# A change to a kernel

A Trainium2 kernel in Tile. Each change is traced through the code before it is run; then its result is given, and at the end why.

## The inputs

From the reference program:

~~~python
D_MODEL = 1024
BATCH = 1
SEQ = 512
DEPTH = 1
N_HEADS = 8
HEAD_DIM = 64
D_ATT = N_HEADS * HEAD_DIM
IDX_HEADS = 8
IDX_DIM = 32
TOPK_MAX = 256
Q_BLOCK = 128
D_RNN = 1024
RNN_BLOCKS = 16
RNN_BW = D_RNN // RNN_BLOCKS
CONV_W = 4
LRU_C = 8.0
D_FF = 2816
EPS = 1e-6
SPLITS = (D_ATT, HEAD_DIM, HEAD_DIM, IDX_HEADS * IDX_DIM, IDX_DIM, IDX_HEADS,
          D_RNN, D_RNN, D_MODEL, D_MODEL)
N_IN = sum(SPLITS)
kernel_name = "hybrid_dsa_rglru_macaron"
_drawn_inputs = setup_inputs
def setup_inputs(seed: int = 0) -> dict:
    key = jax.random.key(seed)
    ks = jax.random.split(key, 24)
    f32 = jnp.float32
    def w(k, shape, fan_in):
        return jax.random.normal(k, shape, f32) * (fan_in ** -0.5)
    def gain(k, shape):
        return 1.0 + 0.01 * jax.random.normal(k, shape, f32)
    u = jax.random.uniform(ks[13], (DEPTH, D_RNN), f32, minval=0.9, maxval=0.999)
    a0 = u ** (1.0 / LRU_C)
    lam = jnp.log(a0) - jnp.log1p(-a0)
    return {
        "x": jax.random.normal(ks[0], (BATCH, SEQ, D_MODEL), f32),
        "ffn1_norm": gain(ks[1], (DEPTH, D_MODEL)),
        "ffn1_wg": w(ks[2], (DEPTH, D_MODEL, D_FF), D_MODEL),
        "ffn1_wu": w(ks[3], (DEPTH, D_MODEL, D_FF), D_MODEL),
        "ffn1_wd": w(ks[4], (DEPTH, D_FF, D_MODEL), D_FF),
        "mix_norm": gain(ks[5], (DEPTH, D_MODEL)),
        "w_in": w(ks[6], (DEPTH, D_MODEL, N_IN), D_MODEL),
        "conv_w": w(ks[7], (DEPTH, CONV_W, D_RNN), CONV_W),
        "conv_b": 0.01 * jax.random.normal(ks[8], (DEPTH, D_RNN), f32),
        "rg_wa": w(ks[9], (DEPTH, RNN_BLOCKS, RNN_BW, RNN_BW), RNN_BW),
        "rg_ba": 0.01 * jax.random.normal(ks[10], (DEPTH, D_RNN), f32),
        "rg_wx": w(ks[11], (DEPTH, RNN_BLOCKS, RNN_BW, RNN_BW), RNN_BW),
        "rg_bx": 0.01 * jax.random.normal(ks[12], (DEPTH, D_RNN), f32),
        "rg_lam": lam,
        "w_att_proj": w(ks[14], (DEPTH, D_ATT, D_MODEL), D_ATT),
        "w_rnn_proj": w(ks[15], (DEPTH, D_RNN, D_MODEL), D_RNN),
        "w_out": w(ks[16], (DEPTH, D_MODEL, D_MODEL), D_MODEL),
        "ffn2_norm": gain(ks[17], (DEPTH, D_MODEL)),
        "ffn2_wg": w(ks[18], (DEPTH, D_MODEL, D_FF), D_MODEL),
        "ffn2_wu": w(ks[19], (DEPTH, D_MODEL, D_FF), D_MODEL),
        "ffn2_wd": w(ks[20], (DEPTH, D_FF, D_MODEL), D_FF),
        "final_norm": gain(ks[21], (D_MODEL,)),
    }
def setup_inputs(seed=0):
    import zlib
    import numpy as np
    out = dict(_drawn_inputs(seed))
    spreads = {}
    factors = {'ffn1_norm': 8.0,
     'mix_norm': 7.183,
     'conv_b': 12.101,
     'rg_ba': 64.0,
     'rg_bx': 64.0,
     'ffn2_norm': 55.463,
     'final_norm': 30.109}
    for name, (base, spread) in spreads.items():
        noise = np.random.default_rng([zlib.crc32(name.encode()), seed]).standard_normal(out[name].shape)
        drawn = base * np.exp(spread * noise) if base else spread * noise
        out[name] = __import__('jax').numpy.asarray(drawn.astype(out[name].dtype))
    for name, factor in factors.items():
        out[name] = (out[name] * factor).astype(out[name].dtype)
    return out
~~~

## The kernel

This version passes the check below. Parts that the changes do not touch are left out, as marked.

~~~python
from contextlib import ExitStack
import numpy as np
import concourse.bass as bass
import concourse.tile as tile
from concourse import mybir
from concourse._compat import with_exitstack
from concourse.masks import make_identity
F32 = mybir.dt.float32
F32R = mybir.dt.float32r
AF = mybir.ActivationFunctionType
ALU = mybir.AluOpType
P = 128
S = 512
D = 1024
KD = D // P
DFF = 2816
KF = DFF // P
NH = 8
HD = 64
TOPK = 128
QB = 128
NQ = S // QB
EPS = 1e-6
NEG = -3.0e38
TAKEN = -3.4e38
SPLIT = -3.2e38
ENGINES = {mybir.EngineType.PE, mybir.EngineType.DVE, mybir.EngineType.Activation, mybir.EngineType.Pool, mybir.EngineType.SP}
EARLY, LATE, SLACK, HEADS = 0.3, 1.0, 1.5, 4
AHEAD, GATELAG = 5, 8.0
SLACKI = 2.5
GROUP = 2
AS = 3
SLOTS = 60
RAWS = 3
QLAG = 10.0
WARM = 8
HS = S // 2
LEAD = 4
PLAIN, PAIRS, TAIL = 6, 8, 3
DIRECT = 4
SUMS_FROM, SUMS_TO, SUMS_LEFT = 8, 60, 8
ORDER = """
i0 i1 k0 v0 e0 e1 q0 q1 x0 x1 x2 x3 g0 a0 x4 g1 g2 q2 q3 g3 r2 r3
x5 a1 x6 r4 g4 x7 a2 g5 g6 r5 r6 g7 a3 a4 a5 r7 a6 a7 R0 R1 R2 R3
R4 R5 R6 A0 A1 A2 A3 A4 A5 R7 A6 A7 O0 O1 O2 O3 O4 O5 O6 O7
"""
V_G1, V_GM, V_G2, V_GF = 0, 8, 16, 24
V_CW, V_CB, V_BA, V_BX, V_LAM = 32, 64, 72, 80, 88
NV = 96
class Plan:
    HOP = {"PE": 0.2, "DVE": 0.12, "ACT": 0.12, "POOL": 0.15, "SP": 0.0, "DMA": 0.0}
    SAME = 0.08
    def __init__(self):
        self.clear()
    def clear(self):
        self.time = dict.fromkeys(("PE", "DVE", "ACT", "POOL", "SP", "DMA"), 0.0)
        self.ready, self.read, self.writer, self.table = {}, {}, {}, None
        self.live = {}
    def seen(self, name, by):
        writer = self.writer.get(name)
        if writer is None:
            return -1.0
        return self.ready[name] + ((0.0 if by == "PE" else self.SAME) if writer == by else self.HOP[writer])
    def engine(self, which, engine):
        return Planned(self, which, engine)
    def add(self, which, cost, outs, ins):
        start = self.time[which]
        for i in ins:
            start = max(start, self.seen(i.name, which))
        for o in outs:
            start = max(start, self.ready.get(o.name, -1.0), self.read.get(o.name, -1.0))
        end = self.time[which] = start + cost
        for i in ins:
            self.read[i.name] = max(end, self.read.get(i.name, 0.0))
        for o in outs:
            self.ready[o.name], self.writer[o.name] = end, which
    def copy(self, out, src, by="SP"):
        size = int(np.prod(out.shape)) * 4
        self.add(by, 0.65, (), (src,))
        if out.shape[0] == P:
            for n in (self.ready, self.read):
                self.time[by] = max(self.time[by], n.get(out.name, 0.0))
        self.time["DMA"] = max(self.time["DMA"], self.time[by]) + size / 3.4e5
        self.writer[out.name] = "DMA"
        self.ready[out.name] = self.read[src.name] = self.time["DMA"] + (3.0 if out.shape[0] == P else QLAG)
    def take(self, tag, tile):
        self.live.setdefault(tag, {})[tile.name] = False
        return tile
    def drop(self, *tiles):
        for held in self.live.values():
            for t in tiles:
                if t.name in held:
                    held[t.name] = True
    def free(self, tag, bufs):
        held, now = self.live.setdefault(tag, {}), self.time["PE"]
        for n in [n for n, dropped in held.items() if dropped and self.read.get(n, 0.0) + 0.2 < now]:
            del held[n]
        return bufs - len(held)
class Planned:
    TABLES = {"Exp": "exp", "Tanh": "exp", "Silu": "silu", "Sqrt": "sqrt", "Sigmoid": "sigmoid"}
    def __init__(self, plan, which, engine):
        self.plan, self.which, self.engine = plan, which, engine
    def cost(self, name, aps, args, summed):
# ... lines 104 to 110 left out
        if self.which == "ACT":
            table = self.TABLES.get(next((a.name for a in args if isinstance(a, AF)), None))
            held = self.plan.table
            same = not table or table == held or (table == "exp" and "Tanh" in str(args) and held in ("sigmoid", "silu"))
            self.plan.table = held if same else table
            load = 0.0 if same else 1.3
# ... lines 117 to 119 left out
        if self.which == "DVE":
            fast = name in ("tensor_scalar", "tensor_copy") and all(bass.MemoryType.PSUM not in str(a.space) for a in aps)
            more = 0.06 * any(a.shape[-1] == 1 for a in aps[1:]) + 0.09 * (aps[0].shape[0] < P)
            if name == "max":
# ... lines 124 to 127 left out
    def dma_start(self, out, src, **kw):
        self.plan.copy(out, src, self.which)
        return self.engine.dma_start(out, src, **kw)
    def __getattr__(self, name):
        call = getattr(self.engine, name)
        def emit(*args, **kw):
            given = list(args) + list(kw.values())
            aps = [a for a in given if hasattr(a, "space")]
            outs = aps[:1] + ([kw["accum_out"]] if "accum_out" in kw else [])
            if name == "tensor_tensor_reduce":
                outs.append(args[-1])
            self.plan.add(self.which, self.cost(name, aps, given, "accum_out" in kw), outs, aps[1:])
            return call(*args, **kw)
        return emit
@with_exitstack
def hybrid_kernel(ctx, tc, xt, vec, w1u, w1d, wm, wki, wrg, watt, wrnn, wout, w2u, w2d, gf, out):
    nc = tc.nc
    plan = Plan()
    V, A = plan.engine("DVE", nc.vector), plan.engine("ACT", nc.scalar)
    G, T = plan.engine("POOL", nc.gpsimd), plan.engine("PE", nc.tensor)
    Q = plan.engine("SP", nc.sync)
    const = ctx.enter_context(tc.tile_pool(name="const", bufs=1))
    resid = ctx.enter_context(tc.tile_pool(name="resid", bufs=1))
    big = ctx.enter_context(tc.tile_pool(name="big", bufs=SLOTS))
    ptp = ctx.enter_context(tc.tile_pool(name="ptp", bufs=1))
    raw = ctx.enter_context(tc.tile_pool(name="raw", bufs=RAWS))
    wsp = ctx.enter_context(tc.tile_pool(name="wsp", bufs=3))
    tmp = ctx.enter_context(tc.tile_pool(name="tmp", bufs=4))
    patt = ctx.enter_context(tc.tile_pool(name="patt", bufs=3))
    small = ctx.enter_context(tc.tile_pool(name="small", bufs=4))
    psp = ctx.enter_context(tc.tile_pool(name="psp", bufs=4, space=bass.MemoryType.PSUM))
    scr = ctx.enter_context(tc.tile_pool(name="scr", bufs=1, space=bass.MemoryType.DRAM))
# ... lines 160 to 162 left out
    def nm(s):
        cnt[0] += 1
        return f"{s}_{cnt[0]}"
    def slot(dt=F32, name="s"):
        return plan.take("slot", big.tile([P, S], dt, tag="slot", name=nm(name)))
    def work(name="t", cols=S):
        return plan.take("tmp", tmp.tile([P, cols], F32, tag="tmp", name=nm(name)))
    def awork(name="a"):
        return patt.tile([P, S], F32, tag="att", name=nm(name))
    def psum(tag="mm"):
        return psp.tile([P, S], F32, tag=tag, name=nm(tag))
    def psaux():
        return psum("aux")
    vt = const.tile([P, NV], F32, name="vt")
    x = [resid.tile([P, S], F32, name=f"x{k}") for k in range(KD)]
    ident = const.tile([P, P], F32, name="ident")
    mean = const.tile([P, P], F32, name="mean")
    epst = const.tile([P, 1], F32, name="epst")
    acc = resid.tile([P, S], F32, name="acc")
    rstd = resid.tile([P, S], F32, name="rstd")
    def col(base, k):
        return vt[:, base + k:base + k + 1]
    WMAX = KD * P
    def wtiles(cols):
        r = raw.tile([P, WMAX], F32, tag="raw", name=nm("wr"))[:, :cols]
        h = wsp.tile([P, WMAX], F32R, tag="wh", name=nm("wh"))[:, :cols]
        l = wsp.tile([P, WMAX], F32R, tag="wl", name=nm("wl"))[:, :cols]
        return r, h, l
    def wsplit(r, h, l):
        A.activation(h, r, AF.Copy)
        V.tensor_sub(l, r, f(h))
    def wload(src, cols):
        r, h, l = wtiles(cols)
        Q.dma_start(r, src)
        wsplit(r, h, l)
        return h, l
    def mm3(ps, w, c, y, start, stop):
        h, l = w
        yh, yl = y
        T.matmul(ps, h[:, c], yh, start=start, stop=False)
        T.matmul(ps, h[:, c], yl, start=False, stop=False)
        T.matmul(ps, l[:, c], yh, start=False, stop=stop)
    def gemm(ps, w, ys, ks, first=True, last=True, m=P, since=0, upto=None):
        n = len(ks)
        for i, k in list(enumerate(ks))[since:upto]:
            mm3(ps, w, slice(i * m, (i + 1) * m), ys[k], first and i == 0, last and i == n - 1)
    def split(src, h, l):
        A.activation(h, src, AF.Copy)
        V.tensor_sub(l, src, f(h))
    def square(k, sq, E):
        if E is A:
            A.activation(sq, x[k], AF.Square)
        else:
            E.tensor_mul(sq, x[k], x[k])
    def norm_sum(k):
        if k == 0:
            square(k, acc, A)
        else:
            sq = work("sq")
            square(k, sq, A)
            V.tensor_add(acc, acc, sq)
            plan.drop(sq)
    def norm_tile(k, g, sums=True):
        if sums:
            norm_sum(k)
        yh, yl = slot(F32R, "yh"), slot(F32R, "yl")
        A.activation(yh, x[k], AF.Copy, scale=col(g, k))
        V.scalar_tensor_tensor(yl, x[k], col(g, k), f(yh), op0=ALU.mult, op1=ALU.subtract)
        return yh, yl
    def waits(which, *tiles, aux=0, att=0, slots=0, key=None, mm=0, tmps=0, late=LATE):
        return which, tiles, aux, att, slots, key, mm, tmps, late
    def norm_steps(*sums, blocks=range(NQ)):
        pc, n = psaux(), len(blocks)
        for i, a in enumerate(sums):
            if i:
                yield waits("PE", a)
            for j, b in enumerate(blocks):
                T.matmul(pc[:, j * QB:(j + 1) * QB], a[:, b * QB:(b + 1) * QB], mean, start=i + j == 0,
                         stop=i == len(sums) - 1 and j == n - 1)
        yield waits("ACT", pc)
        sd = small.tile([P, NQ], F32, tag="st", name=nm("sd"))[:, :n]
        A.activation(sd, pc.rearrange("p (b c) -> p b c", c=QB)[:, :n, 0], AF.Sqrt, bias=epst)
        yield waits("DVE", sd)
        rs = small.tile([P, NQ], F32, tag="m8", name=nm("rs"))[:, :n]
# ... lines 247 to 251 left out
        yield waits("ACT", pb)
        A.activation(rstd[:, blocks[0] * QB:(blocks[-1] + 1) * QB], pb, AF.Copy)
    def norm_rest(steps):
        for _ in steps:
            pass
    lo, hi = slice(0, HS), slice(HS, S)
    class Blocks:
        def __init__(self, a11, a12, a21, a22):
            self.a11, self.a12, self.a21, self.a22 = a11, a12, a21, a22
            self.s1, self.s2, self.s3, self.s4 = (scr.tile([P, S], F32, name=nm("scr")) for _ in range(4))
        def stages(self):
            plain, adds = nc.gpsimd.dma_start, lambda o, i: nc.gpsimd.dma_start(o, i, accum_op=ALU.add)
            return [
                [(nc.sync.dma_start, self.s1, self.a21), (nc.sync.dma_start, self.s3, self.a21)],
                [(adds, self.s1, self.a22), (adds, self.s3, self.a11)],
                [(plain, self.s2, self.s1)],
                [(adds, self.s2, self.a11)],
                [(plain, self.s4, self.s2)],
                [(adds, self.s4, self.a12)],
            ]
    def sums_in_turn(blocks):
        lists, groups = [b.stages() for b in blocks], []
        for n in range(len(lists) + 10):
            groups.append([t for u, l in enumerate(lists) if 0 <= n - u <= 10 and (n - u) % 2 == 0 for t in l[(n - u) // 2]])
        return groups
    def moving_operands(g):
        moving.update((n, []) for n in ("n11", "b21", "t2", "t1", "r", "q", "n22"))
        held = []
        for k in ("pth", "ptl"):
            t = ptp.tile([P, NQ * S], F32R, tag=k, name=nm("cm"))
            held.extend(t[:, i * S:(i + 1) * S] for i in range(NQ))
        def rounded(name, src, sign=1.0):
            o = held.pop(0) if len(held) else slot(F32R, "cm")
            moving[name].append(o)
            A.activation(o[:, lo], src, AF.Copy, scale=sign)
            return o, src
        def moved(name, src, soon=False):
            o, _ = rounded(name, src)
            if soon:
                V.tensor_sub(o[:, hi], src, f(o[:, lo]))
                return
            A.activation(o[:, hi], src, AF.Copy, scale=-1.0)
            G.dma_start(o[:, hi], src, accum_op=ALU.add)
        def negated(o, src):
            V.scalar_tensor_tensor(o[:, hi], src, -1.0, f(o[:, lo]), op0=ALU.mult, op1=ALU.subtract)
        for j in range(KD // 2):
            a, b = slot(F32, "ca"), slot(F32, "cb")
            if j % 2 == 0:
                rs, qs = awork("cr"), slot(F32, "cq")
            r, q = (t[:, (lo, hi)[j % 2]] for t in (rs, qs))
            for o, k in ((a, j), (b, j + KD // 2)):
                V.scalar_tensor_tensor(o, x[k], col(g, k), rstd, op0=ALU.mult, op1=ALU.mult)
            n11 = rounded("n11", a[:, lo], -1.0)
            n22 = rounded("n22", b[:, hi], -1.0)
            V.tensor_sub(r, a[:, hi], b[:, hi])
            V.tensor_sub(a[:, hi], a[:, hi], a[:, lo])
            moved("b21", b[:, lo])
            yield
            negated(*n11)
            V.tensor_sub(a[:, lo], b[:, hi], a[:, hi])
            V.tensor_sub(q, b[:, lo], a[:, lo])
            moved("t1", a[:, hi], j == KD // 2 - 1)
            moved("t2", a[:, lo], j == KD // 2 - 1)
            yield
            negated(*n22)
            moved("r", r)
            moved("q", q)
            yield
    def ffn_act(pg, pu):
        tg, tu = work("tg"), slot(F32, "h")
        V.tensor_mul(tg, pg, rstd)
        A.activation(tg, tg, AF.Silu)
        V.tensor_mul(tu, pu, rstd)
        V.tensor_mul(tu, tu, tg)
        return tu
    def weight_blocks(wu, n0):
        H = KD // 2 * P
        got = []
        for w in range(KF - n0 - DIRECT):
            u, v = (wu[n0 + DIRECT + w // 2 * 2 + i, w % 2] for i in range(2))
            got.append(Blocks(u[:, :H], u[:, H:], v[:, :H], v[:, H:]))
        return got
    class W:
        pass
    def ffn_up(y, wu, n0, hs, g, waiting=(), given=(), ahead=None, blocks=None):
        H = KD // 2 * P
        f0 = n0 + DIRECT
        count = KF - f0
        ws = [W() for _ in range(count)] if blocks else []
        for w, o in enumerate(ws):
            o.j = w % 2
        direct = [(n, j) for n in range(n0, f0) for j in range(2)]
        raws, split_, sums, gates = list(given), [], [], []
        def source(i):
            p, w = stream[i]
            b = blocks[w]
            return {1: b.a11, 2: b.a12, 3: b.s4, 4: b.a22, 5: b.s1, 6: b.s2, 7: b.s3}[p]
        def fetch():
            n = len(raws)
            if n < len(direct):
                r = raw.tile([P, WMAX], F32, tag="raw", name=nm("wr"))
                Q.dma_start(r, wu[direct[n]])
                raws.append(r)
            elif blocks and 2 * (n - len(direct)) < len(stream):
                r = raw.tile([P, WMAX], F32, tag="raw", name=nm("wr"))
                for i in range(2):
                    Q.dma_start(r[:, i * H:(i + 1) * H], source(2 * (n - len(direct)) + i))
                raws.append(r)
        def prepare_direct():
            r = raws[len(split_)]
            h, l = (wsp.tile([P, WMAX], F32R, tag=t, name=nm(t)) for t in ("wh", "wl"))
            split_.append((h, l))
            A.activation(h, r, AF.Copy)
            yield
            V.tensor_sub(l, r, f(h))
# ... lines 367 to 379 left out
        def together(*steps):
            steps = list(steps)
            while steps:
                for i in list(steps):
                    try:
                        next(i)
                    except StopIteration:
                        steps.remove(i)
        def load(w):
            o = W()
            n, o.j = f0 + w // 2 * 2, w % 2
            o.first = n
            o.x = raw.tile([P, WMAX], F32, tag="raw", name=nm("wr"))
            o.s1, o.s3, o.a22 = (slot(F32, t) for t in ("s1", "s3", "a22"))
            u, v = wu[n, o.j], wu[n + 1, o.j]
            Q.dma_start(o.x, u)
            Q.dma_start(o.s1, v[:, :H])
            Q.dma_start(o.s3, v[:, :H])
            Q.dma_start(o.a22, v[:, H:])
            ws.append(o)
            yield
            G.dma_start(o.s1, v[:, H:], accum_op=ALU.add)
            G.dma_start(o.s3, u[:, :H], accum_op=ALU.add)
        stream = []
# ... lines 404 to 409 left out
        def add_weights(i):
            p, w = stream[i] if i < len(stream) else (0, 0)
            o = ws[w]
            if p == 6:
                o.s2 = slot(F32, "s2")
                V.tensor_add(o.s2, o.s1, o.x[:, :H])
            if p == 3:
                o.s4 = slot(F32, "s4")
                V.tensor_add(o.s4, o.s2, o.x[:, H:])
        def prepare(i):
            if blocks:
                if i % 2 == 0:
                    units.append([wsp.tile([P, WMAX], F32R, tag=t, name=nm(t)) for t in ("wh", "wl")])
# ... lines 423 to 431 left out
            if i % 2 == 0:
                units.append([wsp.tile([P, WMAX], F32R, tag=t, name=nm(t)) for t in ("wh", "wl")])
# ... lines 434 to 458 left out
        def joined(o, t):
            V.tensor_add(o, t[:, lo], t[:, hi])
# ... lines 461 to 501 left out
        def wide_step(i):
# ... lines 503 to 505 left out
            if done:
                p, o, first = done[0], ws[done[1]], ws[done[1] - 1]
                copies(p, o)
                if p in (2, 3):
                    reads(p, o, first)
            if i + LEAD < len(stream):
                prepare(i + LEAD)
            if done and p not in (2, 3):
                reads(p, o, first)
            for t in ready:
                A.activation(t, t, AF.Silu)
        def results(i):
            p, w = stream[i]
            o = ws[w]
            if p == 1:
# ... lines 521 to 547 left out
        with tc.manual_schedule(engines=ENGINES):
# ... lines 549 to 551 left out
            operands, norm = moving_operands(g), norm_steps(acc)
            for d, (n, j) in enumerate(direct):
                sums.append(psum(("aux", "mm")[n % 2]))
                if d == 1:
                    norm_rest(norm)
                    hs.extend(ffn_act(*p) for p in waiting)
                gemm(sums[d], split_[d], y, range(KD), last=False, upto=KD // 2)
                steps = [results_direct(d - 1)] if d else []
                if d + 2 < len(direct):
# ... lines 561 to 566 left out
                if d == 0:
                    for _ in range(3):
                        next(norm)
                if blocks:
                    pass
                elif d in (4, 6):
                    load_ = load(len(ws))
                if d >= 4 and not blocks:
                    next(load_, None)
                if d > 1:
                    next(operands, None)
                gemm(sums[d], split_[d], y, range(KD), first=False, since=KD // 2)
                if d > 1:
                    next(operands, None)
            for _ in operands:
                pass
            for i in range(len(stream)):
                products(i)
                if not i:
                    together(results_direct(len(direct) - 1))
                if blocks:
                    wide_step(i)
                elif i:
                    results(i - 1)
                if i + LEAD < len(stream):
                    if not blocks:
                        prepare(i + LEAD)
                elif not ahead or i + LEAD - len(stream) < PLAIN - f0:
                    halve(hs, f0 + i + LEAD - len(stream))
                if ahead:
                    ahead(i - len(stream))
                if i % 14 == 12 and i // 14 < f0:
                    halve(hs, i // 14)
                if blocks:
                    if i % 14 == 3:
                        next_sums()
                    continue
                if i % 7 == 1 and len(ws) < count:
                    load_ = load(len(ws))
                next(load_, None)
            if blocks:
                wide_step(len(stream))
            else:
                results(len(stream) - 1)
    def halve(hs, n):
        if type(hs[n]) is not tuple:
            hh, hl = slot(F32R, "hh"), slot(F32R, "hl")
            split(hs[n], hh, hl)
            hs[n] = hh, hl
    class Down:
        pass
    def down_blocks(wd):
        part = lambda b, j: wd[b * (PAIRS // 2) + j // 2][:, j % 2 * S:(j % 2 + 1) * S]
        return [Blocks(*(part(b, j) for b in range(4))) for j in range(PAIRS)]
    def block_down(hs, wd, sums, blocks=None):
        d = Down()
# ... lines 623 to 626 left out
        steps += [(7, j) for j in range(PAIRS)] + [("D", 1, k) for k in (4, 5)] + [(4, j) for j in range(PAIRS)]
        index = {s: i for i, s in enumerate(steps)}
        tasks = {}
        def task(i, *fs):
            tasks.setdefault(i, []).extend(fs)
        def block(b, j):
            i, half = b * (PAIRS // 2) + j // 2, j % 2 * S
            return wd[i][:, half:half + S]
        units, turned, ra, raws, s3, ones = {}, {}, {}, {}, {}, {}
        def source(i):
            if steps[i][0] == "D":
                _, h, k = steps[i]
                return wd[2 * PAIRS + h * (PLAIN // 2) + k // 2][:, k % 2 * S:(k % 2 + 1) * S]
            p, j = steps[i]
            b = blocks[j]
            return {1: b.a11, 2: b.a12, 3: b.s4, 4: b.a22, 5: b.s1, 6: b.s2, 7: b.s3}[p]
        def load_pair(i):
            raws[i] = raw.tile([P, WMAX], F32, tag="raw", name=nm("wr"))
            for n in range(2):
                Q.dma_start(raws[i][:, n * S:(n + 1) * S], source(i + n))
        def split_pair(i):
            units[i // 2] = [wsp.tile([P, WMAX], F32R, tag=t, name=nm(t)) for t in ("wh", "wl")]
            wsplit(raws.pop(i), *units[i // 2])
        def fetch(key, i):
            def load():
                raws[key] = raw.tile([P, WMAX], F32, tag="raw", name=nm("wr"))
                Q.dma_start(raws[key], wd[i])
            return load
        def unit(i, src):
            def split_():
                if i % 2 == 0:
                    units[i // 2] = [wsp.tile([P, WMAX], F32R, tag=t, name=nm(t)) for t in ("wh", "wl")]
                wsplit(src(), *(t[:, i % 2 * S:(i % 2 + 1) * S] for t in units[i // 2]))
            return split_
        a = lambda j: hs[PLAIN + 2 * j]
        b = lambda j: hs[PLAIN + 2 * j + 1]
        def differences(j):
            def subs():
                if j % 2 == 0:
                    ra[j // 2] = slot(F32, "cr")
                V.tensor_sub(ra[j // 2][:, (lo, hi)[j % 2]], a(j)[:, hi], b(j)[:, hi])
                V.tensor_sub(a(j)[:, hi], a(j)[:, hi], a(j)[:, lo])
            return subs
        SRC = {1: lambda j: a(j)[:, lo], 5: lambda j: a(j)[:, hi], 6: lambda j: a(j)[:, lo], 3: lambda j: b(j)[:, hi],
               7: lambda j: ra[j // 2][:, (lo, hi)[j % 2]], 4: lambda j: a(j)[:, lo], 2: lambda j: b(j)[:, lo]}
        def operand(p, j, soon):
            def make():
                o, src = slot(F32R, "cm"), SRC[p](j)
                turned[p, j] = o
                sign = -1.0 if p in (1, 3) else 1.0
                A.activation(o[:, lo], src, AF.Copy, scale=sign)
                if sign < 0:
                    V.scalar_tensor_tensor(o[:, hi], src, -1.0, f(o[:, lo]), op0=ALU.mult, op1=ALU.subtract)
                elif soon:
                    V.tensor_sub(o[:, hi], src, f(o[:, lo]))
                else:
                    A.activation(o[:, hi], src, AF.Copy, scale=-1.0)
                    G.dma_start(o[:, hi], src, accum_op=ALU.add)
            return make
        def moved_operand(i, p, j):
            if p == 1:
                task(j, differences(j))
            before = {1: 6, 6: 6, 7: i - j - 1, 4: i - index[3, j]}.get(p, 5)
            if p == 6:
                task(i - before - 1, lambda j=j: V.tensor_sub(a(j)[:, lo], b(j)[:, hi], a(j)[:, hi]))
            if p == 4:
                task(i - before - 1, lambda j=j: V.tensor_sub(a(j)[:, lo], b(j)[:, lo], a(j)[:, lo]))
            task(i - before, operand(p, j, p != 4))
        used = []
        assert len(steps) % 2 == 0
        for i, st in enumerate(steps):
# ... lines 698 to 718 left out
            elif p == 7:
                src = lambda j=j: s3[j]
            else:
                src = lambda j=j: sums[j]
            if p == 5:
                def base(j=j):
                    Q.dma_start(sums[j], block(2, j))
                def add(j=j):
                    G.dma_start(sums[j], block(3, j), accum_op=ALU.add)
                task(3 * j // 2 + 2, base)
                task(3 * j // 2 + 4, add)
            if p == 7:
                def base(j=j):
                    s3[j] = slot(F32, "s3")
                    Q.dma_start(s3[j], block(2, j))
                def add(j=j):
                    G.dma_start(s3[j], block(0, j), accum_op=ALU.add)
                task(i - 27, base)
                task(i - 25, add)
            if p == 6:
                def one(j=j):
                    ones[j] = work("a1")
                    Q.dma_start(ones[j], block(0, j))
                def second(j=j):
                    V.tensor_add(sums[j], sums[j], ones[j])
# ... lines 744 to 746 left out
                def fourth(j=j):
                    G.dma_start(sums[j], block(1, j), accum_op=ALU.add)
# ... lines 749 to 751 left out
        used.sort()
        for n, (first, last, key, i) in enumerate(used):
            at = first - 5
            if n >= RAWS:
# ... lines 756 to 758 left out
        def tasks_at(i):
            for t in tasks.pop(i, ()):
                t()
        d.steps, d.index, d.tasks, d.tasks_at, d.units, d.turned = steps, index, tasks, tasks_at, units, turned
        return d
    ADDS = {1: [(0, 0, -1)], 5: [(1, 1, 1)], 6: [(1, 0, -1)], 3: [(1, 0, -1)], 7: [(1, 1, 1)], 2: [(0, 0, 1)], 4: [(0, 1, 1)]}
    CHAIN = {6: 1, 7: 1, 4: 1, 3: 5}
# ... lines 766 to 771 left out
    WS = [wtiles(KD * P) for _ in range(3)]
    WP = [psum() for _ in range(3)]
# ... lines 774 to 776 left out
    CH = 2
    for k in range(KD):
        if k:
            Q.dma_start(x[k], xt[k])
        if k % CH == 0:
            c = slice(k * P, (k + CH) * P)
            for i in range(3):
                (nc.scalar if i and not k else Q).dma_start(WS[i][0][:, c], wsrc[i][:, c])
    warm = small.tile([P, 1], F32, tag="st", name="warm")
    A.activation(warm, epst, AF.Silu)
    AH = [ptp.tile([P, NQ * S], F32, tag=k, name=nm("ahead")) for k in ("pth", "ptl")]
    AH = [t[:, i * WMAX:(i + 1) * WMAX] for t in AH for i in range(2)]
    for r, src in zip(AH, (w1u[1, 1], w1u[2, 0], w1u[2, 1], w1u[3, 0])):
        Q.dma_start(r, src)
    def given(r):
        h, l = (wsp.tile([P, WMAX], F32R, tag=t, name=nm(t)) for t in ("wh", "wl"))
        wsplit(r, h, l)
        return h, l
    y = []
    for k in range(KD):
        y.append(norm_tile(k, V_G1, False))
        if k % CH == 0:
            c = slice(k * P, (k + CH) * P)
            for r, h, l in WS:
                wsplit(r[:, c], h[:, c], l[:, c])
        for i in range(3):
            mm3(WP[i], WS[i][1:], slice(k * P, (k + 1) * P), y[k], k == 0, k == KD - 1)
    pu, w = psum(), given(AH[0])
    for k in range(KD):
        norm_sum(k)
    gemm(pu, w, y, range(KD))
    hs = []
    sums = []
    d1 = block_down(hs, w1d, sums)
    ffn_up(y, w1u, 2, hs, V_G1, ((WP[0], WP[1]), (WP[2], pu)), AH[1:], d1.tasks_at)
    BLOCKS2U = weight_blocks(w2u, 0)
    BLOCKS2D = down_blocks(w2d)
    sum_groups, sums_done = sums_in_turn(BLOCKS2U + BLOCKS2D), [0]
    def next_sums():
        if sums_done[0] < len(sum_groups):
            for move, o, s_ in sum_groups[sums_done[0]]:
                move(o, s_)
            sums_done[0] += 1
    cc = const.tile([P, 8], F32, name="cc")
    hb = vt[:, V_BX:V_BX + 8]
    def decay():
        zt = slot(F32, "zt")
        z, e, s_, s2 = (zt[:, 8 * i:8 * i + 8] for i in range(4))
        lam = vt[:, V_LAM:V_LAM + 8]
        A.activation(z, lam, AF.Abs)
        A.activation(e, z, AF.Exp, scale=-1.0)
        yield
        V.tensor_scalar(z, e, 2.0, None, op0=ALU.add)
        V.reciprocal(z, z)
        V.tensor_mul(s_, e, z)
        V.tensor_mul(s2, s_, s_)
        V.memset(cc, 1.0 / 17)
        for d in (15, 13, 11, 9, 7, 5, 3, 1):
# ... lines 835 to 837 left out
        yield
        V.tensor_mul(cc, cc, s_)
        V.tensor_scalar(z, lam, -1.0, 0.0, op0=ALU.mult, op1=ALU.max)
        V.scalar_tensor_tensor(cc, cc, 2.0, z, op0=ALU.mult, op1=ALU.add)
# ... lines 842 to 849 left out
    def columns(job):
        return 4 if job[0] == "A" else KD, 40 if job[0] == "k" else P
    def mixer_fetch():
        if len(mixer_raws) < len(jobs):
            job = jobs[len(mixer_raws)]
            n, m = columns(job)
            r = raw.tile([P, WMAX], F32, tag="raw", name=nm("wr"))
            Q.dma_start(r[:, :n * m], kinds[job[0]](int(job[1:])))
            mixer_raws.append(r)
    def mixer_begin():
        if len(mixer_begun) < len(jobs):
            n, m = columns(jobs[len(mixer_begun)])
            r = mixer_raws[len(mixer_begun)]
            h, l = (wsp.tile([P, WMAX], F32R, tag=t, name=nm(t)) for t in ("wh", "wl"))
            if m == P:
                A.activation(h[:, :n * P], r[:, :n * P], AF.Copy)
            else:
                v = lambda t, w: t[:, :n * w].rearrange("p (k c) -> p k c", c=w)
                rv, hv = v(r, m), v(h, P)
                A.activation(hv[:, :, 0:m], rv, AF.Copy)
                A.activation(hv[:, :, m:64], rv[:, :, 0:64 - m], AF.Copy)
            mixer_begun.append((r, h, l))
    def mixer_prepare():
        if len(mixer_ws) < len(mixer_begun):
            n, m = columns(jobs[len(mixer_ws)])
            r, h, l = mixer_begun[len(mixer_ws)]
            if m == P:
                V.tensor_sub(l[:, :n * P], r[:, :n * P], f(h[:, :n * P]))
            else:
                v = lambda t, w: t[:, :n * w].rearrange("p (k c) -> p k c", c=w)
                rv, hv = v(r, m), v(h, P)
                V.tensor_sub(hv[:, :, 64:64 + m], rv, f(hv[:, :, 0:m]))
            mixer_ws.append((h, l))
    y, banks1 = [], {}
    steps, index, last = d1.steps, d1.index, len(d1.steps) - TAIL
    def chain1(p, m):
        key = CHAIN.get(p, p), m // 2
        if key not in banks1:
            banks1[key] = psum("aux" if p == 2 else "mm")
        return banks1[key][:, (lo, hi)[m % 2]]
    def products1(i, ms=range(KD // 2)):
        h, l = (t[:, i % 2 * S:(i % 2 + 1) * S] for t in d1.units[i // 2])
        if steps[i][0] == "D":
            _, half, k = steps[i]
            hh, hl = hs[k]
            for m in ms:
                if k == 0:
                    banks1["D", half, m] = psum("aux")
                c, o = slice(m * P, (m + 1) * P), banks1["D", half, m]
                T.matmul(o, h[:, c], hh, start=k == 0, stop=False)
                T.matmul(o, h[:, c], hl, start=False, stop=False)
# ... lines 901 to 904 left out
        for m in ms:
            starts = p in (1, 2, 5) and j == 0 and m % 2 == 0
            o, c, opens = chain1(p, m), slice(m * P, (m + 1) * P), dict(skip_group_check=True)
            T.matmul(o, h[:, c], t[:, lo], start=starts, stop=False, **opens)
            T.matmul(o, h[:, c], t[:, hi], start=False, stop=False, **opens)
            T.matmul(o, l[:, c], t[:, lo], start=False, stop=j == PAIRS - 1, **opens)
    def result1(p, m, s_, half, sign):
        r = x[half * KD // 2 + m][:, (lo, hi)[s_]]
        V.scalar_tensor_tensor(r, chain1(p, m), 0.5 * sign, r, op0=ALU.mult, op1=ALU.add)
    def results1(i):
        st = steps[i]
        if st[0] == "D":
            if st[2] == PLAIN - 1:
                for m in range(KD // 2):
                    r = x[st[1] * KD // 2 + m]
                    V.scalar_tensor_tensor(r, banks1["D", st[1], m], 0.5, r, op0=ALU.mult, op1=ALU.add)
        elif st[1] == PAIRS - 1:
            for a in ADDS[st[0]]:
                for m in range(KD // 2):
                    result1(st[0], m, *a)
    def norm_round(k, c):
        if c == hi:
            y.append((slot(F32R, "yh"), slot(F32R, "yl")))
        sq = work("sq")
        A.activation(sq[:, c], x[k][:, c], AF.Square)
        A.activation(y[k][0][:, c], x[k][:, c], AF.Copy, scale=col(V_GM, k))
        yield
        V.scalar_tensor_tensor(y[k][1][:, c], x[k][:, c], col(V_GM, k), f(y[k][0][:, c]), op0=ALU.mult, op1=ALU.subtract)
        V.tensor_add(acc[:, c], acc[:, c], sq[:, c])
# ... lines 934 to 945 left out
    with tc.manual_schedule(engines=ENGINES):
# ... lines 947 to 949 left out
        for i in range(last):
            if i == 0:
                for k in ("pth", "ptl"):
                    t = ptp.tile([P, NQ * S], F32, tag=k, name=nm("sm"))
# ... lines 954 to 990 left out
    plan.live = {}
# ... lines 992 to 995 left out
    def aux():
        return plan.take("aux", psaux())
    def main():
        return plan.take("mm", psum())
    def att(name):
        return plan.take("att", awork(name))
# ... lines 1002 to 1004 left out
        which, tiles, na, nt, ns, key, nm, nw, late = item[0]
# ... lines 1006 to 1017 left out
    def advance(items, item):
        try:
            item[0] = next(item[1])
            return True
        except StopIteration:
            items.remove(item)
            return False
# ... lines 1025 to 1077 left out
    def top_keys():
        for _ in range(1, NQ):
# ... lines 1080 to 1084 left out
            for r in range(TOPK // 8):
                m8 = small.tile([P, 8], F32, tag="m8", name=nm("m8"))
# ... lines 1087 to 1092 left out
    def head(qb, half, j, out, before):
# ... lines 1094 to 1098 left out
        KH, KL = KV
# ... lines 1100 to 1106 left out
        st = small.tile([P, 4], F32, tag="st", name=nm("st"))
# ... lines 1108 to 1128 left out
        if not out:
            out["n"] = 0
            for k in ("pth", "ptl"):
                out[k] = ptp.tile([P, NQ * S], F32R, tag=k, name=nm(k)).rearrange("p (b c) -> p b c", c=S)
        pth, ptl = out["pth"], out["ptl"]
        c = slice(j * QB, (j + 1) * QB)
        p3 = pt[:, :nk].rearrange("p (b c) -> p b c", c=QB)
        A.activation(pth[:, :qb + 1, c], p3, AF.Copy)
# ... lines 1137 to 1144 left out
        for b in range(qb + 1):
            T.matmul(po, vvv[:, b, :], pth[:, b, :], start=b == 0, stop=False)
            T.matmul(po, vvv[:, b, :], ptl[:, b, :], start=False, stop=b == qb)
        if qb == NQ - 1 and half:
            plan.drop(VV[0])
        yield waits("ACT", po, att=1)
# ... lines 1151 to 1162 left out
    def tick():
        for item in list(follow):
            while due(item) and advance(follow, item):
                pass
        moved = True
        while moved:
            moved = False
            heads = sum(i[2] for i in active)
            if todo and ready >= {"QS", "index"} and todo[0][0] in AM and heads < HEADS:
                qb, half, j = todo.pop(0)
                n = qb * 2 + half - 1
# ... lines 1174 to 1178 left out
    def idle():
        plan.time["PE"] += 3 * S / 2.4e3
        idles.append(1)
        assert len(idles) < 500, [(i[0], i[1]) for i in follow + active]
        tick()
    idles = []
    lasts, starts_ = {}, {}
    def run_jobs():
# ... lines 1187 to 1189 left out
        for i, job in enumerate(jobs):
            ys, then = uses[job[0]](int(job[1:]))
            n, m = columns(job)
            follow.extend([None, start()] for start in starts_.get(i, ()))
            while plan.free("mm", 4) < 1:
                idle()
            ps = main()
            for k in range(n):
                if m == P:
                    mm3(ps, ws[i], slice(k * P, (k + 1) * P), ys[k], k == 0, k == n - 1)
                else:
                    if k:
                        T.matmul(ps[:m, :], ws[i][0][:, k * P:k * P + m], ys[k][1], start=False, stop=False)
                    T.matmul(ps[:64 + m, :], ws[i][0][:, k * P:k * P + 64 + m], ys[k][0], start=k == 0, stop=k == n - 1)
                    if not k:
                        T.matmul(ps[:m, :], ws[i][0][:, k * P:k * P + m], ys[k][1], start=False, stop=False)
                if k == 1:
                    mixer_begin()
                if k == 2:
                    n_sums = (len(sum_groups) - SUMS_LEFT) * (i - SUMS_FROM) // (SUMS_TO - SUMS_FROM)
                    while sums_done[0] < min(n_sums, len(sum_groups) - SUMS_LEFT):
                        next_sums()
                if k == 3:
                    mixer_prepare()
                    mixer_fetch()
                if k == n - 1:
                    ws[i] = None
                    for pair in lasts.get(i, ()):
                        plan.drop(*pair)
                    follow.append([waits("DVE", ps), then(ps)])
                tick()
        while follow:
            idle()
    wi = const.tile([P, NQ * 8], F32, name="wi")
    KI = slot(F32R, "KI")
    QI = []
    for k in ("pth", "ptl"):
        q = ptp.tile([P, NQ * S], F32R, tag=k, name=nm("QI"))
        QI.extend(q[:, j * S:(j + 1) * S] for j in range(4))
    KV, VV, QS = [], [], []
    gates, ATT, rnn, hrec, RN, SGR, SGA, M, MS, y2 = [], [], [], [], [], [], [], [], [], []
    YN = []
# ... lines 1232 to 1250 left out
    def index_query(t):
        def then(ps):
# ... lines 1253 to 1262 left out
            for j in range(4):
                q = QI[4 * t + j]
                for g, src in enumerate((qh, ql, qh, ql)):
                    yield waits("PE", src)
                    Q.dma_start(f(q[32 * g:32 * g + 32, :]), f(src[32 * j:32 * j + 32, :]))
# ... lines 1268 to 1286 left out
    def key_value(ps):
# ... lines 1288 to 1292 left out
        KH, KL = slot(F32R, "KH"), slot(F32R, "KL")
# ... lines 1294 to 1296 left out
        for b in range(NQ):
            T.transpose(pv[:, b * 64:(b + 1) * 64], kv[64:128, b * QB:(b + 1) * QB], ident[64:128, 64:128])
        for o in (slice(0, 64), slice(64, 128)):
            A.activation(KH[o, :], kv[0:64, :], AF.Copy)
        yield waits("ACT", pv)
# ... lines 1302 to 1390 left out
    GK, GC = (2 / np.pi) ** 0.5, 0.044715
# ... lines 1392 to 1423 left out
        def then(ps):
            yield waits("DVE" if early else "ACT", ps, slots=1, **({"key": "norm"} if early else {}))
            sg = slot(F32, "sg")
            SG.append(sg)
            if early:
                V.tensor_mul(sg, ps, rstd)
                yield waits("ACT", sg)
                A.activation(sg, sg, AF.Tanh, scale=0.5)
            else:
                A.activation(sg, ps, AF.Tanh, scale=0.5)
            plan.drop(ps)
        return then
    def merge_rnn(ps):
        m = SGR.pop(0)
        yield waits("DVE", m)
        V.scalar_tensor_tensor(m, m, 1.0, ps, op0=ALU.add, op1=ALU.mult)
        plan.drop(ps)
        M.append(m)
        if len(M) == KD:
            for r in RN:
                plan.drop(*r)
# ... lines 1445 to 1459 left out
    def output(t):
        def then(ps):
            V.scalar_tensor_tensor(x[t], ps, 0.5, x[t], op0=ALU.mult, op1=ALU.add)
            plan.drop(ps)
            yield waits("ACT", x[t], slots=2, tmps=1)
            y2.append(norm_tile(t, V_G2))
        return then
    class Late:
        def __init__(self, got):
            self.got = got
        def __getitem__(self, k):
            while len(self.got()) <= k:
                idle()
            return self.got()[k]
    AT = []
    def split_attention():
        while active or todo:
            yield waits("SP")
        for at in ATT:
            yield waits("ACT", at, slots=2)
            h, l = slot(F32R, "ath"), slot(F32R, "atl")
            A.activation(h, at, AF.Copy)
            yield waits("DVE", h)
            V.tensor_sub(l, at, f(h))
            plan.drop(at)
            AT.append((h, l))
# ... lines 1486 to 1507 left out
    with tc.manual_schedule(engines=ENGINES):
# ... lines 1509 to 1513 left out
    def turn(k):
        if k == 0:
            for t in ("pth", "ptl"):
                xr.append(ptp.tile([P, NQ * S], F32, tag=t, name=nm("xr")).rearrange("p (m c) -> p m c", m=2))
        ps = psum("mm")
        for m in range(NQ):
            T.transpose(ps[:, m * QB:(m + 1) * QB], x[k][:, m * QB:(m + 1) * QB], ident)
        for h in range(2):
            A.activation(xr[h][:, :, k * P:(k + 1) * P], ps[:, h * HS:(h + 1) * HS].rearrange("p (m c) -> p m c", m=2), AF.Copy)
    banks = {}
    def chain(p, m):
        key = CHAIN.get(p, p), m
        if key not in banks:
            banks[key] = psum("aux" if p == 2 else "mm")
        return banks[key]
# ... lines 1529 to 1549 left out
    def rows(m, half):
        return xr[m // 2][:, m % 2, half * S:(half + 1) * S]
# ... lines 1552 to 1566 left out
    def gains():
        for half in range(2):
            gb.append(slot(F32, "gb"))
            Q.dma_start(gb[-1], gf[half * S:(half + 1) * S].partition_broadcast(P))
    st_ = lambda name, tag: small.tile([P, 4], F32, tag=tag, name=nm(name))
    def squares(m, half, ss, E=A):
        sq, r = work("sq"), rows(m, half)
        if E is A:
            A.activation(sq, r, AF.Square, accum_out=ss)
        else:
            V.tensor_tensor_reduce(sq, r, r, 1.0, 0.0, ALU.mult, ALU.add, ss)
    norms = {}
    def norm_first(m, half):
        ss = norms[m] = st_("ss", "st")
        squares(m, half, ss[:, 0:1])
        V.tensor_scalar(ss[:, 1:2], ss[:, 0:1], 1.0 / D, EPS, op0=ALU.mult, op1=ALU.add)
    def norm_second(m, half):
        squares(m, half, norms[m][:, 2:3])
        norm_root(m)
    def norm_root(m):
        ss = norms[m]
        A.activation(ss[:, 3:4], ss[:, 2:3], AF.Sqrt, scale=1.0 / D, bias=ss[:, 1:2])
        rs = norms[m] = st_("rs", "m8")
        V.reciprocal(rs[:, 0:1], ss[:, 3:4])
    def weighted(m):
        r = rows(m, 0)
        V.tensor_mul(r, r, gb[0])
    def scaled(m, E=Q):
        rs, o = norms[m][:, 0:1], [slot(F32, "o") for _ in range(2)]
        A.activation(o[0], rows(m, 0), AF.Copy, scale=rs)
        E.dma_start(out[m * QB:(m + 1) * QB, :S], o[0])
        V.scalar_tensor_tensor(o[1], rows(m, 1), rs, gb[1], op0=ALU.mult, op1=ALU.mult)
        Q.dma_start(out[m * QB:(m + 1) * QB, S:], o[1])
# ... lines 1600 to 1611 left out
    with tc.manual_schedule(engines=ENGINES):
# ... lines 1613 to 1639 left out
def _tiles(w, kt, m=P):
    k, n = w.shape
    return w.reshape(kt, P, n // m, m).transpose(2, 1, 0, 3).reshape(n // m, P, kt * m)
def _cols(v):
    return v.reshape(-1, KD, P).transpose(2, 0, 1).reshape(P, -1)
def _layout(i):
    def blocks(d):
        t = d[0].reshape(KF, P, 2, S)
        pairs = t[PLAIN:].reshape(PAIRS // 2, 2, 2, P, 2, S).transpose(4, 2, 0, 3, 1, 5).reshape(2 * PAIRS, P, 2 * S)
        plain = t[:PLAIN].reshape(PLAIN // 2, 2, P, 2, S).transpose(3, 0, 2, 1, 4).reshape(PLAIN, P, 2 * S)
        return np.concatenate([pairs, plain])
# ... lines 1651 to 1675 left out
def kernel(**inputs):
    import concourse.bacc as bacc
    from concourse.bass_utils import run_bass_kernel_spmd as run
    arrays = {k: np.ascontiguousarray(v) for k, v in _layout({k: np.asarray(v) for k, v in inputs.items()}).items()}
    nc = bacc.Bacc("TRN2", target_bir_lowering=False, num_devices=1)
    args = [nc.dram_tensor(k, v.shape, mybir.dt.from_np(v.dtype), kind="ExternalInput").ap() for k, v in arrays.items()]
    args.append(nc.dram_tensor("out", (S, D), F32, kind="ExternalOutput").ap())
    with tile.TileContext(nc) as tc:
        hybrid_kernel(tc, *args)
    r = run(nc, [arrays], core_ids=[0])
    return r.results[0]["out"][None]
~~~

## The check

Each version is built for the chip and then run in the instruction-level simulator with its race detector on. The run must end, and the outputs must be finite and agree with the reference within bounds. A version can fail by a data race, a semaphore race, a deadlock, NaN or inf, wrong values, a read of memory that it has not written, or a refusal by the build. The simulator fills memory that was never written with NaN and refuses most reads of bytes that still belong to an earlier tile. Tile gives a tile its slot at its first write; tiles of one tag take their slots in the order in which the code first writes them, while other ready work may be reordered; a deadlock over slots is found when the kernel is built.

## Change 1, to the kernel above

~~~diff
--- before.py
+++ after.py
@@ -26,7 +26,7 @@
 SPLIT = -3.2e38
 ENGINES = {mybir.EngineType.PE, mybir.EngineType.DVE, mybir.EngineType.Activation, mybir.EngineType.Pool, mybir.EngineType.SP}
 EARLY, LATE, SLACK, HEADS = 0.3, 1.0, 1.5, 4
-AHEAD, GATELAG = 5, 8.0
+AHEAD, GATELAG = 8, 12.0
 SLACKI = 2.5
 GROUP = 2
 AS = 3
@@ -38,11 +38,11 @@
 LEAD = 4
 PLAIN, PAIRS, TAIL = 6, 8, 3
 DIRECT = 4
-SUMS_FROM, SUMS_TO, SUMS_LEFT = 8, 60, 8
+SUMS_FROM, SUMS_TO, SUMS_PART = 7, 60, 0.78
 ORDER = """
 i0 i1 k0 v0 e0 e1 q0 q1 x0 x1 x2 x3 g0 a0 x4 g1 g2 q2 q3 g3 r2 r3
 x5 a1 x6 r4 g4 x7 a2 g5 g6 r5 r6 g7 a3 a4 a5 r7 a6 a7 R0 R1 R2 R3
-R4 R5 R6 A0 A1 A2 A3 A4 A5 R7 A6 A7 O0 O1 O2 O3 O4 O5 O6 O7
+R4 R5 R6 R7 A0 A1 A2 A3 A4 A5 A6 A7 O0 O1 O2 O3 O4 O5 O6 O7
 """
 V_G1, V_GM, V_G2, V_GF = 0, 8, 16, 24
 V_CW, V_CB, V_BA, V_BX, V_LAM = 32, 64, 72, 80, 88
@@ -262,7 +262,7 @@
         def stages(self):
             plain, adds = nc.gpsimd.dma_start, lambda o, i: nc.gpsimd.dma_start(o, i, accum_op=ALU.add)
             return [
-                [(nc.sync.dma_start, self.s1, self.a21), (nc.sync.dma_start, self.s3, self.a21)],
+                [(plain, self.s1, self.a21), (plain, self.s3, self.a21)],
                 [(adds, self.s1, self.a22), (adds, self.s3, self.a11)],
                 [(plain, self.s2, self.s1)],
                 [(adds, self.s2, self.a11)],
@@ -270,10 +270,9 @@
                 [(adds, self.s4, self.a12)],
             ]
     def sums_in_turn(blocks):
-        lists, groups = [b.stages() for b in blocks], []
-        for n in range(len(lists) + 10):
-            groups.append([t for u, l in enumerate(lists) if 0 <= n - u <= 10 and (n - u) % 2 == 0 for t in l[(n - u) // 2]])
-        return groups
+        lists = [b.stages() for b in blocks]
+        return [t for n in range(len(lists) + 10) for u, l in enumerate(lists)
+                if 0 <= n - u <= 10 and (n - u) % 2 == 0 for t in l[(n - u) // 2]]
     def moving_operands(g):
         moving.update((n, []) for n in ("n11", "b21", "t2", "t1", "r", "q", "n22"))
         held = []
@@ -598,8 +597,7 @@
                 if i % 14 == 12 and i // 14 < f0:
                     halve(hs, i // 14)
                 if blocks:
-                    if i % 14 == 3:
-                        next_sums()
+                    sums_until(SUMS_PART + (1 - SUMS_PART) * min(1.0, i / (0.9 * len(stream))))
                     continue
                 if i % 7 == 1 and len(ws) < count:
                     load_ = load(len(ws))
@@ -793,29 +791,34 @@
         wsplit(r, h, l)
         return h, l
     y = []
-    for k in range(KD):
-        y.append(norm_tile(k, V_G1, False))
-        if k % CH == 0:
-            c = slice(k * P, (k + CH) * P)
-            for r, h, l in WS:
-                wsplit(r[:, c], h[:, c], l[:, c])
-        for i in range(3):
-            mm3(WP[i], WS[i][1:], slice(k * P, (k + 1) * P), y[k], k == 0, k == KD - 1)
-    pu, w = psum(), given(AH[0])
-    for k in range(KD):
-        norm_sum(k)
-    gemm(pu, w, y, range(KD))
+    pu = psum()
+    with tc.manual_schedule(engines=ENGINES):
+        for k in range(KD):
+            y.append(norm_tile(k, V_G1, False))
+            if k % CH == 0:
+                c = slice(k * P, (k + CH) * P)
+                for r, h, l in WS:
+                    wsplit(r[:, c], h[:, c], l[:, c])
+            for i in range(3):
+                mm3(WP[i], WS[i][1:], slice(k * P, (k + 1) * P), y[k], k == 0, k == KD - 1)
+            if k >= KD // 2:
+                norm_sum(k - KD // 2)
+            if k == KD - 2:
+                w = given(AH[0])
+        for k in range(KD // 2, KD):
+            norm_sum(k)
+        gemm(pu, w, y, range(KD))
     hs = []
     sums = []
     d1 = block_down(hs, w1d, sums)
     ffn_up(y, w1u, 2, hs, V_G1, ((WP[0], WP[1]), (WP[2], pu)), AH[1:], d1.tasks_at)
     BLOCKS2U = weight_blocks(w2u, 0)
     BLOCKS2D = down_blocks(w2d)
-    sum_groups, sums_done = sums_in_turn(BLOCKS2U + BLOCKS2D), [0]
-    def next_sums():
-        if sums_done[0] < len(sum_groups):
-            for move, o, s_ in sum_groups[sums_done[0]]:
-                move(o, s_)
+    sum_moves, sums_done = sums_in_turn(BLOCKS2U + BLOCKS2D), [0]
+    def sums_until(part):
+        while sums_done[0] < part * len(sum_moves):
+            move, o, s_ = sum_moves[sums_done[0]]
+            move(o, s_)
             sums_done[0] += 1
     cc = const.tile([P, 8], F32, name="cc")
     hb = vt[:, V_BX:V_BX + 8]
@@ -1205,10 +1208,9 @@
                         T.matmul(ps[:m, :], ws[i][0][:, k * P:k * P + m], ys[k][1], start=False, stop=False)
                 if k == 1:
                     mixer_begin()
-                if k == 2:
-                    n_sums = (len(sum_groups) - SUMS_LEFT) * (i - SUMS_FROM) // (SUMS_TO - SUMS_FROM)
-                    while sums_done[0] < min(n_sums, len(sum_groups) - SUMS_LEFT):
-                        next_sums()
+                step = (i + k / n - SUMS_FROM) / (SUMS_TO - SUMS_FROM)
+                if k % 2:
+                    sums_until(SUMS_PART * min(step, 1.0))
                 if k == 3:
                     mixer_prepare()
                     mixer_fetch()
~~~

### Trace

1. Hunks in order.
   - `AHEAD, GATELAG` become 8 and 12.0. They are planner constants.
   - `SUMS_LEFT` gives way to `SUMS_PART = 0.78`. `SUMS_FROM` becomes 7. In `ORDER`, R7 moves before A0.
   - `stages`: the first two copies of each block (DRAM `s1`, `s3`) go from the sync queue to the gpsimd queue.
   - `sums_in_turn` returns a flat list of moves instead of groups.
   - `ffn_up` with `blocks`: `sums_until(...)` runs at every stream step.
   - Start of the kernel: `pu = psum()` moves up. The loop over k now sits in `tc.manual_schedule`. `norm_sum` is interleaved, and `given(AH[0])` moves into the loop at `k == KD - 2` (tags wh, wl).
   - `sums_until` replaces `next_sums`.
   - `run_jobs`: the sums are issued at odd k.

2. Planner constants. The uses of `AHEAD` and `GATELAG` lie in lines left out, so nothing is inferred from them. `ORDER` has 22 + 22 + 20 = 64 jobs before and after, with the same members. R7 comes after r7 and after R6, and `merge_rnn` still appends KD = 8 entries to `M`, now all before the first A job.

3. Could the flat list break the dependency order within a block? Stage s of block u sits at n = u + 2s, and the list runs over n in order, so each block's stages stay in order. The bytes are the same `s1`..`s4` scratch tiles, and those go through Tile's pool, which tracks writes and reads. `plain` is `nc.gpsimd.dma_start`, already used DRAM to DRAM for `s2` and `s4`; without a cast it is legal on that queue. The Trainium skill's DMA page says that two DMAs on the same queue are not ordered, and that the completion semaphore must be awaited; Tile emits those waits from the tile accesses. Closed.

4. Are the sums written before they are fetched? `weight_blocks(w2u, 0)` gives 22 - 0 - 4 = 18 blocks and `down_blocks` gives 8, so 26 blocks of 2+2+1+1+1+1 = 8 moves, 208 in all. In the mixer the limit is 0.78 * 208 = 162.24, so 163 moves are issued.
   - Groups through n = 23 hold 14 finished blocks (112 moves) plus 48, that is 160. The next three moves finish block 14 and advance blocks 16 and 18.
   - Blocks 15 to 17 are therefore unfinished when the second up product starts. With 18 * 7 = 126 stream steps, the part at i = 80 is 0.78 + 0.22 * 80/113.4 = 0.935, or 195 moves. Block 17's last move lies in group 27, at or below move 188. The pair of blocks 16 and 17 is consumed in the last 14 or so steps, if the stream goes by pairs; its order is left out.
   - At i = 114 the part is 1.0 and all 208 are issued.
   - Negative `step` for i < 7 makes `sums_until` a no-op, and `min` caps it at job 67, past the last job, so the mixer's end needs a check: at i = 63, k = 7, n = 8, step = (63.875 - 7) / 53 = 1.07, capped at 1.0. The cap is in fact reached at i = 60, which corrects the "job 67" above.

   The printed lines show margin, and the exact fetch steps are left out.

5. PSUM at the start. `WP` takes three "mm" tiles and `pu` is the fourth, with `bufs=4`. The first write to `pu` is still in the gemm after the loop, and four slots hold four tiles. Nothing to release.

6. `norm_sum` order. At k = 4..7 it handles x[0..3], and after the loop x[4..7]. `norm_sum(0)` writes `acc` first and the others add to it. `sq` uses tag tmp with 4 slots, each read by one `tensor_add` right behind it. All x tiles were loaded earlier. `norm_tile(k, V_G1, False)` does not touch `acc`. Closed.

7. The moved `given(AH[0])`. Pool: `wsp = ctx.enter_context(tc.tile_pool(name="wsp", bufs=3))`. `WS = [wtiles(KD * P) for _ in range(3)]` makes three tiles of tag wh and three of tag wl. `given` makes one more of each: a fourth tile in a three-slot tag. Does a slot come free for it?
   - The oldest wh tile is `WS[0][1]`. Its first write is the split at k = 0. Its readers are `mm3(WP[i], WS[i][1:], slice(k * P, (k + 1) * P), ...)` at every k from 0 to 7. The last three matmuls on it read columns 896:1024 at k = 7.
   - The slot therefore frees only when the PE has run the k = 7 matmuls with WS[0]. The same holds for wl and for WS[1] and WS[2], so no other slot of the tag frees sooner.

8. What do the k = 7 matmuls need? They take `y[7]`, from `norm_tile(7, ...)`: `A.activation(yh, x[k], AF.Copy, scale=col(g, k))` on ScalarE, then the subtraction on VectorE. That call is in iteration k = 7.
   - `w = given(AH[0])` is in iteration k = 6 (KD - 2 = 6), and its first instruction is `A.activation(h, r, AF.Copy)`, also on ScalarE.
   - Code order on ScalarE: yh[6]; the three splits at k = 6 (6 % 2 == 0, columns 768:1024); square of x[2]; the copy into the fourth wh; then yh[7].

9. Can yh[7] pass in front of the copy? Without a manual schedule, other ready work could be reordered, and the old code placed `given` after the whole loop anyway, behind every reader of `WS`. In the new code the block is inside `tc.manual_schedule(engines=ENGINES)`, and ENGINES lists PE, DVE, Activation, Pool and SP, so each engine keeps the order as written. The Trainium skill's PSUM page adds that the ScalarE queue is strict FIFO, so the hardware would not reorder it either.

10. The cycle: the copy into the fourth wh waits for the release of `WS[0]`'s wh; the release waits for the PE's k = 7 matmuls; those wait for yh[7]; yh[7] stands behind the copy on ScalarE. VectorE shows a second instance: the fourth wl's `tensor_sub` waits likewise and stands in front of yl[7]. Could an earlier iteration avoid it? The splits at k = 6 complete the weights, but splitting is a write, not the last read. Could lines left out give back a slot before this? The missing lines next to `WS` come before the loop, while the k = 7 reads are printed inside it. The cycle depends on no timing.

11. Remaining: `AH[0]`'s raw bytes live in ptp and are loaded by `Q.dma_start` before the loop, so the source is sound. `gemm(pu, w, y, range(KD))` after the loop would read a correct `w`, if reached.

12. Weighing. The sums and the queue move close on printed lines as far as these go. The slot cycle of tags wh and wl is met on every schedule that keeps the written order, before anything runs. The forecast is a deadlock over slots, found when the kernel is built. Residual doubt rests on how strictly the manual schedule keeps ScalarE's order.

Verdict before the run: it deadlocks (chance of passing: 6 in 100).

### Result

The version deadlocked.

~~~text
DeadlockException: Deadlock detected!
Tile wh_33_282 (needed by I-284, InstActivation from kernel.py::140) is waiting for a slot of tag 'wh' of pool 'wsp' (bufs=3); all of that tag's slots are held by wh_3_117, wh_6_120, wh_9_123.
Tile wr_52_372 (needed by I-373, InstDMACopy from kernel.py::130) is waiting for a slot of tag 'raw' of pool 'raw' (bufs=3); all of that tag's slots are held by wr_42_341, wr_43_343, wr_44_345.
If the tiles on a line above must be live at the same time, raise bufs= for their tag or give some of them another tag.
  line 1685, in kernel: with tile.TileContext(nc) as tc:
~~~

## Trying a fix

Steps 7 to 10 of the trace found this fault: wh_33_282, refused a slot of tag wh with bufs=3, is the tile of `given(AH[0])`. The holders wh_3_117, wh_6_120 and wh_9_123 are the three WS tiles. The second line, wr_52_372 behind wr_42_341 to wr_44_345, is likely the stall's consequence in `ffn_up`.

~~~diff
--- before.py
+++ after.py
@@ -804,5 +804,5 @@
             if k >= KD // 2:
                 norm_sum(k - KD // 2)
-            if k == KD - 2:
+            if k == KD - 1:
                 w = given(AH[0])
         for k in range(KD // 2, KD):
~~~

At `k == KD - 1` the call follows `norm_tile(7, ...)` and every `mm3` on WS, so nothing that frees the wh and wl slots stands behind the copy or the subtraction. The later `norm_sum` calls wait on neither, and `gemm` still gets `w`. No tile is added. The remaining risk is a fault the build hid: a planner-dependent slot shortage from the new constants, or sums fetched too early at steps left out. Chance of passing: 84 in 100.

The patched version passed the check.

The run confirms that moving `given(AH[0])` to `k == KD - 1` cures the slot deadlock for the check; the patched version was not run on a chip. It gives up one iteration of lead. "The later `norm_sum` calls wait on neither" is false: their squares stand behind the copy on ScalarE; placing the call after that loop would avoid this. No run tested the other hunks alone.

## Why change 1 failed

Under a fixed engine order, a tile's wait for a slot must not depend on work written later on the same engine. This follows from the message, in which a tile waits while others hold its tag's slots, and from the order that `tc.manual_schedule(engines=ENGINES)` keeps. Before the change, `given` stood after the whole loop, behind every `norm_tile` and every `WS` read.

On a chip. The build stops while the instructions are being ordered, so no program exists and nothing reaches a chip.

The trace in hindsight. The forecast was right, by the real cause; steps 7 to 10 decided it.

Step 7 is false in "The last three matmuls on it": `mm3` reads `h` in two matmuls and `l` in one, so two fall on that wh tile. Its list of readers also leaves out `V.tensor_sub(l, r, f(h))` in `wsplit`, which reads the wh tile earlier. The finding stands.

Step 2's "now all before the first A job" rests on left-out lines: `merge_rnn` appends after a `yield`, and `due` is not printed. Step 4's 126 stream steps also rest on a left-out `stream`. Its "job 67" is false, as the step itself then says: the cap is reached at i = 60. Its sums recount correctly: 208, 160, 163, 188, 195.

The result settles step 12's doubt about how strictly the written order holds. The failing build never reached a run of the sums; the patched version keeps them unchanged and passed.

To carry over. When work that takes a fresh slot of a full tag is moved earlier inside a `tc.manual_schedule` block, check that the last reads that free a slot need nothing written behind the instruction that takes it on its engine, and nothing written on any engine behind an instruction that waits for it.
